# A change to a kernel

A Trainium2 kernel in raw Bass. Each change is traced through the code before it is run; then its result is given, and at the end why.

## The inputs

From the reference program:

~~~python
D_MODEL = 1024
BATCH = 1
SEQ = 1024
DEPTH = 1
CHUNK = 64
Q_BLOCK = 128
HEAD_DIM = D_MODEL // 16
NEG_INF = -1e30
H_A = 4
H_IDX = 4
D_IDX = HEAD_DIM // 2
TOPK_MAX = 256
H_B = 4
CONV_K = 4
H_C = 4
N_PREV_CHUNKS = 8
MAX_REL_PAST = 128
N_REL = CHUNK + MAX_REL_PAST
H_D = 4
DQ_D = HEAD_DIM // 2
W_A = H_A * HEAD_DIM
W_B = H_B * HEAD_DIM
W_C = H_C * HEAD_DIM
W_D = H_D * 2 * DQ_D
W_BRANCH = W_A
N_BRANCH = 4
COL_SIZES = (W_A, W_A, W_A, H_IDX * D_IDX, D_IDX, H_IDX,
             W_B, W_B, W_B, H_B, H_B, W_B,
             W_C, W_C, W_C,
             W_D, W_D, W_D)
C_IN = sum(COL_SIZES)
N_GROUPS = 4
EXPERTS_PER_GROUP = 8
N_EXPERTS = N_GROUPS * EXPERTS_PER_GROUP
TOP_K_INNER = 2
F_EXPERT = D_MODEL // 2
MOE_BLOCK = 128
kernel_name = 'hybrid_gated_dsa_mlstm_band_diffattn_hmoe'
_drawn_inputs = setup_inputs
def setup_inputs(seed: int = 0) -> dict:
    key = jax.random.key(seed)
    ks = jax.random.split(key, 24)
    f32 = jnp.float32
    nl = DEPTH
    def nrm(k, shape, scale):
        return jax.random.normal(k, shape, f32) * scale
    return {
        'x': nrm(ks[0], (BATCH, SEQ, D_MODEL), 1.0),
        'norm_mix_g': 1.0 + nrm(ks[1], (nl, D_MODEL), 0.01),
        'w_in': nrm(ks[2], (nl, D_MODEL, C_IN), D_MODEL ** -0.5),
        'conv_w': nrm(ks[3], (nl, CONV_K, 2 * W_B), CONV_K ** -0.5),
        'conv_b': nrm(ks[4], (nl, 2 * W_B), 0.01),
        'mlstm_i_bias': nrm(ks[5], (nl, H_B), 0.1),
        'mlstm_f_bias': jnp.linspace(3.0, 6.0, H_B, dtype=f32)[None, :] + nrm(ks[6], (nl, H_B), 0.1),
        'mlstm_norm_g': 1.0 + nrm(ks[7], (nl, W_B), 0.01),
        'relpos_bias': nrm(ks[8], (nl, H_C, N_REL), 0.1),
        'diff_lambda': nrm(ks[9], (nl, 4, DQ_D), 0.1),
        'diff_norm_g': 1.0 + nrm(ks[10], (nl, W_D), 0.01),
        'w_branch': nrm(ks[11], (nl, N_BRANCH, W_BRANCH, D_MODEL), W_BRANCH ** -0.5),
        'w_gate': nrm(ks[12], (nl, D_MODEL, N_BRANCH * D_MODEL), D_MODEL ** -0.5),
        'w_out': nrm(ks[13], (nl, D_MODEL, D_MODEL), (N_BRANCH * D_MODEL) ** -0.5),
        'norm_ffn_g': 1.0 + nrm(ks[14], (nl, D_MODEL), 0.01),
        'router_group_w': nrm(ks[15], (nl, D_MODEL, N_GROUPS), D_MODEL ** -0.5),
        'router_group_b': nrm(ks[16], (nl, N_GROUPS), 0.01),
        'router_expert_w': nrm(ks[17], (nl, D_MODEL, N_EXPERTS), D_MODEL ** -0.5),
        'router_expert_b': nrm(ks[18], (nl, N_EXPERTS), 0.01),
        'expert_w1': nrm(ks[19], (nl, N_EXPERTS, D_MODEL, F_EXPERT), D_MODEL ** -0.5),
        'expert_w3': nrm(ks[20], (nl, N_EXPERTS, D_MODEL, F_EXPERT), D_MODEL ** -0.5),
        'expert_w2': nrm(ks[21], (nl, N_EXPERTS, F_EXPERT, D_MODEL), F_EXPERT ** -0.5),
        'final_norm_g': 1.0 + nrm(ks[22], (D_MODEL,), 0.01),
    }
def setup_inputs(seed=0):
    import zlib
    import numpy as np
    out = dict(_drawn_inputs(seed))
    spreads = {}
    factors = {'norm_mix_g': 2.824,
     'conv_b': 27.349,
     'mlstm_i_bias': 64.0,
     'mlstm_norm_g': 45.869,
     'relpos_bias': 8.0,
     'diff_lambda': 4.0,
     'diff_norm_g': 27.688,
     'router_group_b': 31.801,
     'router_expert_b': 11.526,
     'final_norm_g': 31.862,
     'norm_ffn_g': 5.579}
    for name, (base, spread) in spreads.items():
        noise = np.random.default_rng([zlib.crc32(name.encode()), seed]).standard_normal(out[name].shape)
        drawn = base * np.exp(spread * noise) if base else spread * noise
        out[name] = jnp.asarray(drawn.astype(out[name].dtype))
    for name, factor in factors.items():
        out[name] = (out[name] * factor).astype(out[name].dtype)
    return out
~~~

## The kernel

This version passes the check below. Parts that the changes do not touch are left out, as marked.

~~~python
from contextlib import ExitStack
import concourse.bass as bass
from concourse import mybir
F32 = mybir.dt.float32
F32R = mybir.dt.float32r
I32 = mybir.dt.int32
U32 = mybir.dt.uint32
ALU = mybir.AluOpType
ACT = mybir.ActivationFunctionType
AX = mybir.AxisListType
P = 128
SEQ = 1024
DM = 1024
NT = SEQ // P
KC = DM // P
CH = 64
HD = 64
NH = 4
W = NH * HD
# ... lines 20 to 25 left out
BAND = 640
GW = W + 3 * NH
# ... lines 28 to 51 left out
    sem, count = chain
# ... lines 53 to 57 left out
def build(nc, a):
    ctx = ExitStack()
    with ctx:
        first = 16512
        ctx.enter_context(nc.sbuf_tensor("sbuf_room", [P, 207 * 256], F32))
        def sb(name, shape, at_kb, dt=F32):
            return nc.alloc_sbuf_tensor_at(name, shape, dt, offset=first + int(at_kb * KB))
        early = []
        def sem(name):
            return nc.alloc_semaphore(name=name)
        def early_sem(name):
            early.append(sem(name))
# ... lines 70 to 73 left out
        s.sb, s.sem, s.dram = sb, sem, dram
        s.dve_chain, s.act_chain, s.pool_chain = ((sem(n), [0]) for n in ("dve_chain", "act_chain", "pool_chain"))
        s.psum = ctx.enter_context(nc.psum_tensor("psum", [P, 8, 512], F32))
        s.ident = sb("ident", [P, P], 204)
        s.h_hi, s.h_lo = sb("h_hi", [P, KC, SEQ], 0, F32R), sb("h_lo", [P, KC, SEQ], 32, F32R)
        s.q1, s.k1, s.v1 = sb("q1", [P, 2, SEQ], 64), sb("k1", [P, 2, SEQ], 72), sb("v1", [P, NT, W], 80)
        s.vB = sb("vB", [P, NT, NH, HD + 1], 80)
        s.q2, s.k2, s.v2 = sb("q2", [P, 2, SEQ], 88.25), sb("k2", [P, 2, SEQ], 96.25), sb("v2", [P, NT, W], 104.25)
        s.oB = sb("oB", [P, NT, W], 112.25)
# ... lines 83 to 103 left out
        def split_high(act, i):
            act.wait_ge(s.w_in[i % 2], 16 * (i // 2 + 1))
            nc.scalar.activation(s.w_hi[i % 2][:, :, :], s.w[i % 2][:, :, :], ACT.Copy).then_inc(s.w_high_done, 1)
# ... lines 107 to 137 left out
        s.sem = early_sem
        project(nc, a, s)
        attend(nc, a, s)
        s.sem = late_sem = sem
# ... lines 142 to 160 left out
        s.wa = [[sb(f"wa{j}_{q}", [P, 2, 2, FE], (96, 0)[j] + 8 * q) for q in range(4)] for j in range(2)]
        s.wd = [[sb(f"wd{j}_{q}", [P, 2, DM], 128 + 16 * j + 8 * q) for q in range(2)] for j in range(2)]
        s.wa_in = [[sem(f"wa_in{j}_{q}") for q in range(4)] for j in range(2)]
        s.wa_lo = [[sb(f"wa_lo{j}_{q}", [P, 2, 2, FE], (96, 0)[j] + 8 * q, F32R) for q in range(4)] for j in range(2)]
# ... lines 165 to 169 left out
        s.wb_in = [[sem(f"wb_in{j}_{q}") for q in range(2)] for j in range(2)]
# ... lines 171 to 177 left out
        s.sem = fresh_sem
        mix(nc, a, s)
        routing = route(nc, a, s)
        s.sem = late_sem
        expert = experts(nc, a, s)
        combination = combine(nc, a, s)
        with nc.Block() as block:
            @block.sync
            def _(sp):
# ... lines 187 to 190 left out
            def _(pool):
# ... lines 192 to 195 left out
            def _(pe):
# ... lines 197 to 199 left out
            def _(act):
# ... lines 201 to 204 left out
            def _(dve):
# ... lines 206 to 209 left out
def project(nc, a, s):
    sb, sem, psum = s.sb, s.sem, s.psum
# ... lines 212 to 217 left out
    v_buf = [sb(f"v_buf{i}", [P, 2 * W], 187.25 + 2 * i) for i in range(2)]
# ... lines 219 to 231 left out
    kt = sb("kt", [P, NT, W], 147.25)
# ... lines 233 to 246 left out
    s.gainB, s.gainD = sb("gainB", [P, W], 197.25), sb("gainD", [P, W], 198.25)
# ... lines 248 to 283 left out
        kind, slot = (0, i - T_QC) if i < T_QA else (1, i - T_QA)
        return s.spill[kind, :, slot * SEQ:(slot + 1) * SEQ]
    with nc.Block() as block:
        @block.sync
        def _(sp):
# ... lines 289 to 319 left out
            for t in range(NT):
                sp.wait_ge(tok_taken, 2 * NT + t + 1)
                for kind in range(2):
                    at = 4 * SEQ + t * W
                    sp.dma_start(s.spill[1 - kind, :, at:at + W], v_buf[t % 2][:, kind * W:(kind + 1) * W]
# ... lines 325 to 339 left out
        def _(pool):
            pool.memset(eps[:, :], EPS).then_inc(eps_ready, 1)
            pool.memset(s.ident[:, :], 0.0).then_inc(ident_ready, 1)
            pool.wait_ge(ident_ready, 1)
            pool.affine_select(out=s.ident[:, :], in_=s.ident[:, :], compare_op=ALU.not_equal, fill=1.0,
# ... lines 345 to 369 left out
        def _(act):
            link = chained(act, s.act_chain)
            def h_out(t):
                for q in range(2):
                    act.wait_ge(xT_ready, 2 * t + q + 1)
                    nc.scalar.activation(s.h_hi[:, 4 * q:4 * q + 4, t * P:(t + 1) * P],
                                         psum[:, (2 * t + q) % 4, :].rearrange("p (c n) -> p c n", n=P),
                                         ACT.Copy).then_inc(h_high, 1)
            def tok_out(t):
                act.wait_ge(tok_ready, t + 1)
                nc.scalar.activation(s.g12[:, t, :], psum[:, 4 + t % 4, W:GW], ACT.Copy)
                nc.scalar.activation(s.oB[:, t, :], psum[:, 4 + t % 4, 0:W], ACT.Copy).then_inc(tok_taken, 1)
            act.wait_ge(eps_ready, 1)
            link(nc.scalar.activation(rstd[:, NT - 1:NT], eps[:, 0:1], ACT.Sqrt))
            for t in range(NT + 4):
# ... lines 385 to 393 left out
                if t == 1:
                    for q in range(2):
                        act.wait_ge(w12_in[q], 16)
                        nc.scalar.activation(w12_hi[:, 4 * q:4 * q + 4, :], w12[:, 4 * q:4 * q + 4, :],
                                             ACT.Copy).then_inc(w12_high, 1)
# ... lines 399 to 416 left out
            def v_high(c):
                act.wait_ge(wv_in, 16 * (c + 1))
                for q in range(4):
                    nc.scalar.activation(wv_hi[:, 2 * q:2 * q + 2, :], wv[:, 2 * q:2 * q + 2, :],
                                         ACT.Copy).then_inc(wv_high, 1)
            v_high(0)
            for n in range(4):
                s.after_tile(act, n // 2)
                nc.scalar.activation(idx_qk[:, n // 2, (n % 2) * 512:(n % 2 + 1) * 512], psum[:, n, :],
                                     ACT.Copy).then_inc(idx_proj_taken, 1)
            s.split_high(act, 2)
            n = 0
            for b in idx_blocks:
                for h in range(NH):
# ... lines 431 to 440 left out
                    if n % 3 == 2:
                        t = n // 3
                        act.wait_ge(tok_ready, NT + t + 1)
                        nc.scalar.activation(s.vB[:, t, :, 0:HD],
                                             psum[:, t % 4, 0:W].rearrange("p (h d) -> p h d", d=HD), ACT.Copy)
                        nc.scalar.activation(s.v2[:, t, :], psum[:, t % 4, W:2 * W], ACT.Copy).then_inc(tok_taken, 1)
                    n += 1
            act.wait_ge(gate_cols, 1)
            nc.scalar.activation(s.a_tok[:, :, :], psum[:, 4, 0:NT * NH].rearrange("p (t h) -> p t h", h=NH),
                                 ACT.Copy).then_inc(gate_cols_taken, 1)
# ... lines 451 to 453 left out
            def tile_out(i):
# ... lines 455 to 464 left out
                nc.scalar.activation(dst, psum[:, bank:bank + 2, :].rearrange("p a b -> p (a b)"),
                                     ACT.Copy).then_inc(proj_taken, 1)
# ... lines 467 to 471 left out
            def v_out(t):
# ... lines 473 to 475 left out
                nc.scalar.activation(v_buf[t % 2][:, :], psum[:, t % 4, :], ACT.Copy).then_inc(tok_taken, 1)
# ... lines 477 to 485 left out
            for n in range(NT // 2):
                act.wait_ge(prep_ready, n + 2)
                nc.scalar.activation(kt[:, 2 * n:2 * n + 2, :].rearrange("p t n -> p (t n)"),
                                     psum[:, n % 2, :], ACT.Copy).then_inc(prep_taken, 1)
# ... lines 490 to 504 left out
        def _(dve):
# ... lines 506 to 707 left out
        def _(pe):
# ... lines 709 to 720 left out
            def turn(t):
                pe.wait_ge(normed, t + 1)
                for q in range(2):
# ... lines 724 to 726 left out
                    for c in range(4):
                        ins = nc.tensor.transpose(psum[:, n % 4, c * P:(c + 1) * P],
                                                  xs[:, t, (4 * q + c) * P:(4 * q + c + 1) * P], s.ident[:, :])
# ... lines 730 to 741 left out
            for g in range(2):
                for t in range(NT):
                    ins = nc.tensor.transpose(psum[0:NH, 4 + 2 * g + t // 4, (t % 4) * P:(t % 4 + 1) * P],
                                              s.g12[:, t, NH * (g + 1):NH * (g + 2)], s.ident[:, :])
# ... lines 746 to 749 left out
            def b_ends():
# ... lines 751 to 754 left out
                for t in range(NT):
                    ins = nc.tensor.transpose(psum[:, 3, (NT + t) * NH:(NT + t + 1) * NH],
                                              s.negm[:, t * P:(t + 1) * P], s.ident[0:NH, 0:NH])
                ins.then_inc(prep_ready, 1)
            def b_keys(n):
# ... lines 760 to 763 left out
                for q in range(4):
                    b, c = 2 * n + q // 2, q % 2
                    ins = nc.tensor.transpose(psum[:, n % 2, q * P:(q + 1) * P],
                                              s.k1[:, c, b * P:(b + 1) * P], s.ident[:, :])
# ... lines 768 to 863 left out
            for g in range(2):
                for t in range(NT):
                    at = (g * NT + t) * NH
                    ins = nc.tensor.transpose(psum[:, 4, at:at + NH], rows[g][:, t * P:(t + 1) * P],
                                              s.ident[0:NH, 0:NH])
# ... lines 869 to 885 left out
def attend(nc, a, s):
    sb, sem, psum = s.sb, s.sem, s.psum
    pbuf = [sb(f"pbuf{i}", [P, SEQ], 139.25 + 4 * i) for i in range(4)]
    pt = [sb(f"pt{i}", [P, 512], 155.25 + 2 * i) for i in range(4)]
    sq = sb("sq", [P, NT * NH, HD], 163.25)
    bias = sb("bias", [P, NH, BAND], 112.25)
    mask01 = sb("mask01", [P, 3 * P], 202)
    zeros = sb("zeros", [CAP, DM], 191.25)
    gate_out = [sb(f"gate_out{i}", [P, 512], 187.25 + 2 * i) for i in range(2)]
    s.yT_again = yT_again = [sb("yT_again0", [P, 2, SEQ], 80), sb("yT_again1", [P, 2, SEQ], 72)]
    s.yA = sb("yA", [P, 2, SEQ], 112.25)
    out_of = {"C": s.q1, "A": s.yA}
    q_of = {"B": s.q1, "D": s.q2, "C": s.q1, "A": s.q2}
    k_of = {"B": s.k1, "D": s.k2, "C": s.k1, "A": s.k2}
    gainD, lam = s.gainD, s.lam
    stat = sb("stat", [P, 4, 8], 205.125)
    sums = sb("sums", [P, 2, NH, 2], 205.25)
    inv = sb("inv", [P, NH], 205.375)
    ms = sb("msD", [P, NT * NH], 205.625)
    eps = sb("eps2", [P, 1], 205.875)
    far_of = {"q": sb("q_far", [P, 2, 512], 163.25), "k": sb("k_far", [P, 2, 512], 167.25)}
    far_in = sem("far_in")
    bias_in = sem("bias_in")
    scores_ready, stats_ready, exp_done = sem("scores_ready"), sem("stats_ready"), sem("exp_done")
    diff_ready, pt_ready, pt_copied = sem("diff_ready"), sem("pt_ready"), sem("pt_copied")
    pv_done, out_normed = sem("pv_done"), sem("out_normed")
    squares_summed, roots, y_ready = sem("squares_summed"), sem("roots"), s.y_ready
    gain_ready, band_ready = s.gain_ready, sem("band_ready")
    aneg_ready, mask_ready = sem("aneg_ready"), sem("mask_ready")
    zeros_ready, zeros_stored, gate_taken = sem("zeros_ready"), sem("zeros_stored"), sem("gate_taken")
# ... lines 916 to 921 stand in the diff
    b_units = [(b, h) for b in range(NT) for h in range(NH)]
    units = [(kind, b, h) for kind in "DCA" for b, h in b_units]
    NU = len(units)
    def keys(kind, b):
        k0 = max(0, b - BAND // P + 1) if kind == "C" else 0
        return k0, b + 1 - k0
    def slots(u):
        return (0, 1) if units[u][0] == "D" else (u % 2,)
    def bufs(u):
        return (2 * (u % 2), 2 * (u % 2) + 1) if units[u][0] == "D" else (u % 4,)
    def before(u, of):
        mine = set(of(u))
        return max((v for v in range(u) if mine & set(of(v))), default=None)
    groups = []
    for u, (kind, b, h) in enumerate(units):
        together = 1 if kind == "D" else 2
        if u % together:
            continue
        k0, nk = keys(kind, b)
        for g0 in range(0, nk, 4):
            for r in range(together):
                groups.append((u + r, g0, min(4, nk - g0), g0 + 4 >= nk))
        if u % NB == Y_AT.get(kind):
            groups += [({"D": "B", "C": "D"}[kind], g, 4, False) for g in range(4)]
    ready_after = {g[0]: i + 1 for i, g in enumerate(groups)}
    pv_after, _m = {}, 0
    for g in groups:
        if not isinstance(g[0], str):
            _m += 1
            pv_after[g[0]] = _m
    copied_by = {g[0]: i + 1 for i, g in enumerate(groups) if isinstance(g[0], str)}
    BURST = 3 * KC
    def gates_before(u):
        return BURST * u if u <= NB else BURST * NB + BURST // 2 * (u - NB)
    burst_after = {u: gates_before(u + 1) // BURST - 1 for u in range(NU) if gates_before(u + 1) % BURST == 0}
    def unit_of(t):
        return 2 * t if t <= NB // 2 else NB + 4 * (t - NB // 2)
    high_at = {unit_of(t - 1) + (1 if t <= NB // 2 else 2): NTT + t for t in range(2, NGT)}
    low_at = {unit_of(t - 1) + (2 if t <= NB // 2 else 4): NTT + t for t in range(2, NGT)}
# ... lines 961 to 963 left out
    for kind, _, _ in units:
        n_exp.append(n_exp[-1] + (2 if kind == "D" else 1))
# ... lines 966 to 971 left out
    with nc.Block() as block:
        @block.sync
        def _(sp):
            def bring(kind, done):
# ... lines 976 to 979 left out
                dst = s.v1 if kind == "C" else s.v2
# ... lines 981 to 986 left out
            for k in range(2 * NGT):
# ... lines 988 to 1001 left out
                for n, at in ((0, 12), (1, 41)):
                    if k == at:
                        sp.wait_ge(pt_copied, copied_by["BD"[n]])
# ... lines 1005 to 1008 left out
                if k == 54:
                    sp.wait_ge(out_normed, 2 * NT)
# ... lines 1011 to 1021 left out
        def _(pool):
# ... lines 1023 to 1033 left out
        def _(act):
            link = chained(act, s.act_chain)
            def gate_store(k):
# ... lines 1037 to 1039 left out
                nc.scalar.activation(gate_out[k % 2][:, :], psum[:, 7, :], ACT.Copy).then_inc(gate_taken, 1)
            at, m = [0], [0]
            def copy_group():
                what, g0, ng, last = groups[at[0]]
                act.wait_ge(pt_ready, at[0] + 1)
                src = psum[:, 4 + at[0] % 2, 0:ng * P]
                if isinstance(what, str):
                    c, t0 = g0 % 2, g0 // 2 * 4
                    dst = k_of[what][:, c, t0 * P:(t0 + 4) * P]
                else:
                    dst = pt[m[0] % 4][:, 0:ng * P]
                    if m[0] >= 4:
                        act.wait_ge(pv_done, m[0] - 3)
                    m[0] += 1
                nc.scalar.activation(dst, src, ACT.Copy).then_inc(pt_copied, 1)
                at[0] += 1
            def copy_strings():
                while at[0] < len(groups) and isinstance(groups[at[0]][0], str):
                    copy_group()
            def exp(u):
                kind, b, h = units[u]
                wd = keys(kind, b)[1] * P
                act.wait_ge(stats_ready, n_exp[u] + 1)
                buf = pbuf[bufs(u)[0]][:, 0:wd]
                nc.scalar.activation(buf, buf, ACT.Exp, bias=stat[:, u % 4, 0:1], scale=-1.0,
                                     accum_out=sums[:, b % 2, h, 0:1]).then_inc(exp_done, 1)
            def scale(u):
                wd = keys(*units[u][0:2])[1] * P
                buf = pbuf[bufs(u)[0]][:, 0:wd]
                act.wait_ge(inv_ready, u - NB + 1)
                nc.scalar.activation(buf, buf, ACT.Copy, scale=stat[:, u % 4, 6:7]).then_inc(scaled, 1)
            for u in range(NB + 1):
                if u < NB:
                    kind, b, h = units[u]
                    wd = keys(kind, b)[1] * P
                    prev = before(u, bufs)
                    if prev is not None:
                        act.wait_ge(pt_ready, ready_after[prev])
                    if h == 0 and u // NH >= 2:
                        act.wait_ge(out_normed, u // NH - 1)
                    act.wait_ge(stats_ready, n_exp[u] + 1)
                def diff_exp(r):
                    nc.scalar.activation(pbuf[bufs(u)[r]][:, 0:wd], slot_cols(r, wd), ACT.Exp,
                                         bias=stat[:, u % 4, 2 + r:3 + r], scale=DI ** -0.5,
                                         accum_out=sums[:, b % 2, h, r:r + 1]).then_inc(exp_done, 1)
                if u < NB:
                    diff_exp(0)
                while u and (isinstance(groups[at[0]][0], str) or groups[at[0]][0] < u):
                    copy_group()
                if u < NB:
                    act.wait_ge(stats_ready, n_exp[u] + 2)
# ... lines 1091 to 1096 stand in the diff
                exp(u)
            for u in (NB, NB + 1):
                scale(u)
            for u in range(NB, NU, 2):
                if u == NB + 6:
                    act.wait_ge(squares_summed, 1)
                    act.wait_ge(aneg_ready, 1)
                    nc.scalar.activation(ms[:, :], ms[:, :], ACT.Sqrt, bias=eps[:, 0:1],
                                         scale=1.0 / HD).then_inc(roots, 1)
                copy_group()
                copy_group()
                if u + 2 < NU:
                    exp(u + 2)
                    exp(u + 3)
                if keys(*units[u][0:2])[1] > 4:
                    copy_group()
                    copy_group()
                if u + 2 < NU:
                    scale(u + 2)
                    scale(u + 3)
                gate_store(burst_after[u + 1])
                copy_strings()
                for v in (u + 2, u + 3):
                    if v in high_at:
                        s.split_high(act, high_at[v])
                if u == NU - 4:
                    act.wait_ge(mix_in, 64)
                    nc.scalar.activation(s.wb_hi[0][:, :, :, :], s.wb[0][:, :, :, :], ACT.Copy).then_inc(wb_split, 1)
        @block.vector
        def _(dve):
# ... lines 1127 to 1133 stand in the diff
                                          ).then_inc(out_normed, 1)
# ... lines 1135 to 1143 stand in the diff
                dve.wait_ge(exp_done, 2 * v + 2)
                link(nc.vector.reciprocal(stat[:, v % 4, 4:5], sums[:, b % 2, h, 1:2]))
                link(nc.vector.scalar_tensor_tensor(out=stat[:, v % 4, 5:6], in0=stat[:, v % 4, 4:5],
                                                    scalar=sums[:, b % 2, h, 0:1], in1=lam[:, 4:5],
                                                    op0=ALU.mult, op1=ALU.mult))
                p0, p1 = (pbuf[k][:, 0:wd] for k in bufs(v))
                nc.vector.scalar_tensor_tensor(out=p0, in0=p1, scalar=stat[:, v % 4, 5:6], in1=p0,
                                               op0=ALU.mult, op1=ALU.add).then_inc(diff_ready, 1)
            def maxima(u):
                _, b, h = units[u]
                wd = width(b)
                for r in range(2):
                    dve.wait_ge(scores_ready, 2 * u + r + 1)
                    link(nc.vector.memset(psum[0:CH, 2 * r + (wd - CH) // 512, (wd - CH) % 512:
                                               (wd - CH) % 512 + CH], NEG))
                    link(nc.vector.reduce_max(stat[:, u % 4, r:r + 1], slot_cols(r, wd), AX.X))
                    nc.vector.tensor_scalar(stat[:, u % 4, 2 + r:3 + r], stat[:, u % 4, r:r + 1],
                                            -DI ** -0.5, None, ALU.mult).then_inc(stats_ready, 1)
            def masked(u):
                kind, b, h = units[u]
                wd = keys(kind, b)[1] * P
                dve.wait_ge(scores_ready, NB + u + 1)
                dve.wait_ge(pt_ready, ready_after[before(u, bufs)])
                if kind == "C":
                    dve.wait_ge(band_ready, 1)
                    add = bias[:, h, BAND - wd:BAND]
                elif b < 2:
                    dve.wait_ge(mask_ready, 1)
                    add = mask01[:, b * P:b * P + wd]
# ... lines 1173 to 1179 left out
            def inverse(u):
                _, b, h = units[u]
                dve.wait_ge(exp_done, n_exp[u + 1])
                nc.vector.reciprocal(stat[:, u % 4, 6:7], sums[:, b % 2, h, 0:1]).then_inc(inv_ready, 1)
            def more(u):
                heads = q_of["D"][:, :, :].rearrange("p c (n d) -> p (c n) d", d=HD)
                h = u % NH
                if u == NB + 2:
                    link(nc.vector.tensor_tensor(sq[:, :, :], heads, heads, ALU.mult))
                elif u == NB + 3:
                    nc.vector.tensor_reduce(out=ms[:, :], in_=sq[:, :, :], axis=AX.X, op=ALU.add
                                            ).then_inc(squares_summed, 1)
                elif u == NB + 8:
                    dve.wait_ge(roots, 1)
                    link(nc.vector.reciprocal(ms[:, :], ms[:, :]))
                    link(nc.vector.tensor_tensor(heads, heads, ms[:, :].unsqueeze(2).to_broadcast([P, NT * NH, HD]),
                                                 ALU.mult))
                elif u == NB + 9:
                    yy = q_of["D"][:, :, :].rearrange("p c (t n) -> p c t n", n=P)
                    nc.vector.tensor_tensor(yy, yy, gainD[:, :].rearrange("p (c n) -> p c n", c=2).unsqueeze(2)
                                            .to_broadcast([P, 2, NT, P]), ALU.mult).then_inc(y_ready, 1)
                else:
                    s.select(link, early_selects.get(u, 3) if u < NB else 2 if u < 2 * NB or h == 0 else 1)
            for u in range(NB):
                if u:
                    differ(u - 1)
                maxima(u)
                if u in low_at:
                    s.split_low(dve, low_at[u])
                more(u)
                if u in norm_at:
                    norm(norm_at[u])
            differ(NB - 1)
            for u in range(NB, NU, 2):
                masked(u)
# ... lines 1215 to 1225 stand in the diff
            nc.vector.tensor_tensor(s.wb_lo[0][:, :, :, :], s.wb[0][:, :, :, :],
                                    s.wb_hi[0][:, :, :, :].bitcast(F32), ALU.subtract)
            norm(3 * NT - 1)
        @block.tensor
        def _(pe):
            def head(x, h, t0, n):
                r = HD * (h % 2)
                return x[r:r + HD, h // 2, t0 * P:(t0 + n) * P]
            def score(first, count):
                kind, b, h = units[first]
                k0, nk = keys(kind, b)
                if kind == "D" and (b, h) == (4, 0):
                    pe.wait_ge(far_in, 64)
                if first == NB:
                    pe.wait_ge(c_in, 48)
                if first == 2 * NB:
                    pe.wait_ge(a_in, 48)
                places = [(u, r, slot) for u in range(first, first + count) for r, slot in enumerate(slots(u))]
                for c0 in range(0, nk * P, 512):
                    c1 = min(nk * P, c0 + 512)
                    for u, r, slot in places:
                        h, prev = units[u][2], before(u, slots)
                        if c0 == 0 and prev is not None:
                            if units[prev][0] == "D":
                                pe.wait_ge(exp_done, n_exp[prev] + (r + 1 if kind == "D" else 2))
                            else:
                                pe.wait_ge(stats_ready, n_exp[prev + 1])
                        q, k, q0 = q_of[kind], k_of[kind], 0
                        if kind == "D":
                            row, rows = DI * (2 * (h % 2) + r), DI
                            if c0:
                                q, k, q0, row = far_of["q"], far_of["k"], 512, (row + HD) % P
                        else:
                            row, rows = HD * (h % 2), HD
                        ins = nc.tensor.matmul(psum[:, 2 * slot + c0 // 512, 0:c1 - c0],
                                               q[row:row + rows, h // 2, b * P - q0:(b + 1) * P - q0],
                                               k[row:row + rows, h // 2, k0 * P + c0 - q0:k0 * P + c1 - q0],
# ... lines 1263 to 1294 stand in the diff
                    half, k, r = g // BURST % 2, n // 3, n % 3
                    if g % (2 * BURST) == 0:
                        pe.wait_ge(s.w_low_done, NTT + t + 1)
                    if n == 0 and g:
                        pe.wait_ge(gate_taken, g // BURST)
                    w, x = ((s.w_hi[t % 2], s.h_hi), (s.w_hi[t % 2], s.h_lo), (s.w_lo[t % 2], s.h_hi))[r]
                    ins = nc.tensor.matmul(psum[:, 7, :], w[:, k, :], x[:, k, half * 512:(half + 1) * 512],
                                           start=(n == 0), stop=(n == BURST - 1))
                    if n == BURST - 1:
                        ins.then_inc(s.gate_ready, 1)
            score(0, 1)
            gate(0, BURST // 2)
            waiting, weighed = [], [0]
            def weigh_waiting():
# ... lines 1309 to 1315 stand in the diff
                    ins = nc.tensor.transpose(psum[:, 4 + i % 2, j * P:(j + 1) * P],
                                              pbuf[bufs(what)[0]][:, (g0 + j) * P:(g0 + j + 1) * P], s.ident[:, :])
                ins.then_inc(pt_ready, 1)
            def pair(i):
                u = groups[i][0]
                part = BURST // 3
# ... lines 1322 to 1327 stand in the diff
                    turn(i + r)
                weigh_waiting()
                gate(gates_before(u) + part, part)
                if not groups[i][3]:
                    for r in range(2):
                        pe.wait_ge(pt_copied, i + 2 + r - 1)
                        turn(i + 2 + r)
                    waiting.append(i)
                    weigh_waiting()
                    i += 2
                waiting.append(i)
                gate(gates_before(u) + 2 * part, part)
            for i, (what, g0, ng, last) in enumerate(groups):
                if isinstance(what, str):
                    weigh_waiting()
                    pe.wait_ge(pt_copied, i - 1)
                    if g0 == 0:
                        pe.wait_ge(y_ready, "BD".index(what) + 1)
                    c, t0 = g0 % 2, g0 // 2 * 4
                    for t in range(4):
                        ins = nc.tensor.transpose(psum[:, 4 + i % 2, t * P:(t + 1) * P],
                                                  q_of[what][:, c, (t0 + t) * P:(t0 + t + 1) * P], s.ident[:, :])
                    ins.then_inc(pt_ready, 1)
                    continue
                kind, b, h = units[what]
                if kind != "D":
                    if g0 == 0 and h % 2 == 0:
                        pair(i)
# ... lines 1356 to 1378 stand in the diff
    sb, sem, psum = s.sb, s.sem, s.psum
    order = "BDCA"
    raw = {"A": s.yA, "B": s.yT_again[0], "C": s.q1, "D": s.yT_again[1]}
    y_hi = {n: sb("y_hi" + n, [P, 2, SEQ], 8 * i, F32R) for i, n in enumerate(order)}
    y_lo = {n: sb("y_lo" + n, [P, 2, SEQ], 32 + 8 * i, F32R) for i, n in enumerate(order)}
    wb = s.wb
    wb_lo, wb_hi = s.wb_lo, s.wb_hi
    NG_IN = 5
    gate = [sb(f"gate{i}", [P, SEQ], (160, 164, 168, 176, 180)[i]) for i in range(NG_IN)]
    prod = [sb(f"prod{i}", [P, SEQ], 184 + 4 * i) for i in range(2)]
    mixT = sb("mixT", [P, NT, KC, P], 96)
    s.mix_lo = mix_lo = sb("mix_lo", [P, NT, KC, P], 96, F32R)
    s.mix_hi = mix_hi = sb("mix_hi", [P, NT, KC, P], 128, F32R)
    w_out = sb("w_out", [P, KC, DM], 64)
    s.w_out_lo, s.w_out_hi = sb("w_out_lo", [P, KC, DM], 64, F32R), sb("w_out_hi", [P, KC, DM], 0, F32R)
    w_high, w_low, w_out_in = sem("wo_high"), sem("wo_low"), sem("w_out_in")
    halves = [(h, k) for h in range(2) for k in range(0, KC, 2)]
    gate_in = [sem(f"gate_in{i}") for i in range(NG_IN)]
    wb_in = [sem(f"wbr_in{i}") for i in range(2)]
    y_high, y_low, wb_high, wb_low = sem("y_high"), sem("y_low"), sem("wb_high"), sem("wb_low")
    up_ready, sig_ready, up_used = sem("up_ready"), sem("sig_ready3"), sem("up_used")
    mixed, mix_high, mix_low = (sem(n) for n in ("mixed", "mix_high", "mix_low"))
    def out_part(t, h, k):
        cols = slice(h * 512, (h + 1) * 512)
        for i, (x, w) in enumerate(((mix_hi, s.w_out_hi), (mix_hi, s.w_out_lo), (mix_lo, s.w_out_hi))):
            ins = nc.tensor.matmul(psum[:, 2 * (t % 2) + h, :], x[:, t, k, :], w[:, k, cols],
                                   start=(k == 0 and i == 0), stop=(k == KC - 1 and i == 2))
        return ins
    s.out_part = out_part
    pieces = [(n, k, h) for n in order for h in range(2) for k in range(2)]
    steps = [(d, m) for d in range(KC) for m in range(4)]
    with nc.Block() as block:
        @block.sync
        def _(sp):
            def load_gate(c):
                d, m = steps[c]
                sp.dma_start(gate[c % NG_IN][:, :], s.gate_pre[d * 4 + "ABCD".index(order[m])]
# ... lines 1416 to 1436 left out
        def _(pe):
# ... lines 1438 to 1453 left out
            for n, (h, k0) in enumerate(halves):
                pe.wait_ge(w_low, n + 1)
                for t in range(2):
                    if n == 0:
                        pe.wait_ge(up_used, 4 * KC - 3 + t)
                    for k in range(k0, min(k0 + 2, KC - 1)):
# ... lines 1460 to 1463 left out
        def _(act):
            def high_b(d):
                if d >= 2:
                    act.wait_ge(wb_in[d % 2], 16 * (d // 2))
                nc.scalar.activation(wb_hi[d % 2][:, :, :, :], wb[d % 2][:, :, :, :], ACT.Copy).then_inc(wb_high, 1)
            def high_mix(d):
                act.wait_ge(mixed, d + 1)
                nc.scalar.activation(mix_hi[:, :, d, :], mixT[:, :, d, :], ACT.Copy).then_inc(mix_high, 1)
            def high_w(n):
# ... lines 1473 to 1475 left out
                nc.scalar.activation(s.w_out_hi[:, k:k + 2, cols], w_out[:, k:k + 2, cols], ACT.Copy).then_inc(w_high, 1)
            for n, k, h in pieces:
                cols = slice(h * 512, (h + 1) * 512)
                nc.scalar.activation(y_hi[n][:, k, cols], raw[n][:, k, cols], ACT.Copy).then_inc(y_high, 1)
            high_b(1)
            for c, (d, m) in enumerate(steps):
# ... lines 1482 to 1491 left out
                nc.scalar.activation(gate[c % NG_IN][:, :], gate[c % NG_IN][:, :], ACT.Sigmoid).then_inc(sig_ready, 1)
# ... lines 1493 to 1497 left out
        def _(dve):
# ... lines 1499 to 1519 left out
            for c, (d, m) in enumerate(steps):
# ... lines 1521 to 1528 left out
                nc.vector.tensor_tensor(prod[m > 0][:, :], up, gate[c % NG_IN][:, :], ALU.mult).then_inc(up_used, 1)
# ... lines 1530 to 1547 left out
def route(nc, a, s):
    sb, sem, psum = s.sb, s.sem, s.psum
# ... lines 1550 to 1637 left out
    def scalar(act):
# ... lines 1639 to 1642 left out
        def turned(t):
            for h in range(2):
# ... lines 1645 to 1647 left out
                nc.scalar.activation(xT[t % 2][:, 4 * h:4 * h + 4, :].rearrange("p c n -> p (c n)"),
                                     psum[:, 4 + h, :], ACT.Copy).then_inc(xT_taken, 1)
# ... lines 1650 to 1666 left out
        nc.scalar.activation(s.w_ring[0][:, :], s.wa[0][0][:, :, :, :].rearrange("p c m n -> p (c m n)"),
                             ACT.Copy).then_inc(s.a_high, 1)
    def vector(dve):
        link = chained(dve, s.dve_chain)
        def add(t, h):
# ... lines 1672 to 1674 left out
            half = s.x2[t][:, h * 512:(h + 1) * 512]
            nc.vector.tensor_tensor(half, psum[:, 2 * (t % 2) + h, :], half, ALU.add).then_inc(x2_ready, 1)
# ... lines 1677 to 1803 left out
    def tensor(pe):
# ... lines 1805 to 1816 left out
        def turn(t, h):
# ... lines 1818 to 1820 left out
            for c in range(4):
                k = 4 * h + c
                ins = nc.tensor.transpose(psum[:, 4 + h, c * P:(c + 1) * P],
                                          s.x2[t][:, k * P:(k + 1) * P], s.ident[:, :])
# ... lines 1825 to 1842 left out
        for t in range(2, NT):
            last = t - 1 if t > 2 else 0
# ... lines 1845 to 1853 left out
            for h in range(2):
                turn(last, h)
            project_out(t, 1, (0, 1))
            turned_logits(last)
# ... lines 1858 to 1882 left out
def experts(nc, a, s):
    sb, sem, psum = s.sb, s.sem, s.psum
    wa, wb = s.wa, s.wd
    wa_lo, w_hi, xg, xg_in = s.wa_lo, s.w_ring, s.xg, s.xg_in
    wb_lo = [[sb(f"wb_lo{j}_{q}", [P, 2, DM], 128 + 16 * j + 8 * q, F32R) for q in range(2)] for j in range(2)]
# ... lines 1888 to 1913 left out
    ov = {n: sem("ov_" + n) for n in ("go", "idx", "rows", "weights", "xT", "xT_taken", "up", "glu", "half",
# ... lines 1915 to 1927 left out
    def x_transposes(j):
        for c in range(KC):
            ins = nc.tensor.transpose(psum[:, c // 4, (c % 4) * CAP:(c % 4 + 1) * CAP],
                                      xg[j][:, c * P:(c + 1) * P], s.ident[0:CAP, 0:CAP])
        return ins
    def h_transposes():
        for f in range(FT):
            ins = nc.tensor.transpose(psum[:, 2, f * CAP:(f + 1) * CAP], hid[:, f * P:(f + 1) * P],
                                      s.ident[0:CAP, 0:CAP])
# ... lines 1937 to 1958 left out
    def overflow(eng, body, before=None):
# ... lines 1960 to 1995 left out
    def gpsimd(pool):
# ... lines 1997 to 2000 left out
        def body(i, j, start, last):
# ... lines 2002 to 2024 left out
    def tensor(pe):
# ... lines 2026 to 2066 left out
        def body(i, j, start, last):
# ... lines 2068 to 2076 left out
            if not last:
# ... lines 2078 to 2081 left out
            if not start:
                down(i if j else i - 1, 1 - j, isinstance(i, int) and i * 2 + j == 1, range(1 if last else 2))
# ... lines 2084 to 2086 left out
            if last:
# ... lines 2088 to 2118 left out
    def scalar(act):
        def high_a(i, j, q, used=None, first=False):
# ... lines 2121 to 2124 left out
            nc.scalar.activation(hi_a(j, q, first).rearrange("p c m n -> p (c m n)"),
                                 wa[j][q][:, :, :, :].rearrange("p c m n -> p (c m n)"),
                                 ACT.Copy).then_inc(a_high, 1)
        def high_b(i, j, q, used, end=False):
# ... lines 2129 to 2132 left out
            nc.scalar.activation(dst.rearrange("p f n -> p (f n)"),
                                 wb[j][q][:, :, :].rearrange("p f n -> p (f n)"), ACT.Copy).then_inc(b_high, 1)
        def x_high(i, j, first):
# ... lines 2136 to 2138 left out
            nc.scalar.activation(x_flat(xT_hi[j]), x_banks(), ACT.Copy).then_inc(xT_high, 1)
        def y_end(i):
            act.wait_ge(y_stored[1], i * 16)
            for h in range(2):
                act.wait_ge(b_used, i * 4 + 3 + h)
                half = slice(h * 512, (h + 1) * 512)
                nc.scalar.activation(yo[1][:, half], y_banks(True)[:, h, :], ACT.Copy).then_inc(y_half, 1)
                act.wait_ge(y_half, h + 1)
                act.dma_start(s.ys[(i * 2 + 1) * CAP:(i * 2 + 2) * CAP, half], yo[1][:, half]).then_inc(y_stored[1], 16)
        def y_out(i, j, first):
# ... lines 2149 to 2151 left out
            nc.scalar.activation(yo[j][:, :], y_banks().rearrange("p a b -> p (a b)"),
                                 ACT.Copy).then_inc(y_taken, 1)
            act.wait_ge(y_taken, i * 2 + (j + 1))
            act.dma_start(s.ys[bass.ds((i * 2 + j) * CAP, CAP), :], yo[j][:, :]).then_inc(y_stored[j], 16)
        def body(i, j, start, last):
# ... lines 2157 to 2172 left out
            if not last:
# ... lines 2174 to 2176 left out
            if not (start or last):
                y_out(i if j else i - 1, 1 - j, early)
            act.wait_ge(hT_ready, i * 2 + (j + 1))
            if not (start or last):
                act.wait_ge(b_used, i * 4 + 2 * j)
            nc.scalar.activation(h_flat(hT_of[last][0]), h_bank(), ACT.Copy).then_inc(hT_high, 1)
            if last:
# ... lines 2184 to 2198 left out
        def body(b):
            act.wait_ge(ov["xT"], b + 1)
            nc.scalar.activation(x_flat(xT_ov), x_banks(), ACT.Copy).then_inc(ov["xT_taken"], 1)
# ... lines 2202 to 2204 left out
            nc.scalar.activation(h_flat(hT_ov), h_bank(), ACT.Copy).then_inc(ov["hT_taken"], 1)
            act.wait_ge(ov["y"], b + 1)
            nc.scalar.activation(yo[0][:, :], y_banks().rearrange("p a b -> p (a b)"),
                                 ACT.Copy).then_inc(ov["y_taken"], 1)
# ... lines 2209 to 2211 left out
    def vector(dve):
        def glu(half, value, at=UP):
            nc.vector.tensor_tensor(act_[:, :], psum[0:CAP, at, :], act_[:, :], ALU.mult).then_inc(half, 1)
            dve.wait_ge(half, value)
# ... lines 2216 to 2258 left out
        def body(i, j, start, last):
# ... lines 2260 to 2275 left out
            if not last:
                for q in range(1, 4):
                    low_a(ni, nj, q)
            t_hi, t_lo = hT_of[last]
            if last:
# ... lines 2281 to 2284 left out
            if last:
# ... lines 2286 to 2329 left out
        def body(b):
            dve.wait_ge(ov["glu"], b + 1)
            glu(ov["half"], b + 1).then_inc(ov["hid"], 1)
# ... lines 2333 to 2335 left out
    sb, sem = s.sb, s.sem
# ... lines 2337 to 2445 left out
~~~

## The check

Each version is built for the chip and then run in the instruction-level simulator with its race detector on. The run must end, and the outputs must be finite and agree with the reference within bounds. A version can fail by a data race, a semaphore race, a deadlock, NaN or inf, wrong values, a read of memory that it has not written, or a refusal by the build. The simulator fills memory that was never written with NaN and refuses most reads of bytes that still belong to an earlier tile.

## Change 1, to the kernel above

~~~diff
--- before.py
+++ after.py
@@ -916,6 +916,8 @@
     gate_stored = [sem(f"gate_stored{i}") for i in range(2)]
     yT_stored, c_in, a_in = sem("yT_stored"), sem("c_in"), sem("a_in")
     mix_in, wb_split = sem("mix_in"), sem("wb_split")
+    outT = sb("outT", [P, W], 196)
+    outT_copied, back_ready = sem("outT_copied"), sem("back_ready")
     NB = NT * NH
     Y_AT = {"D": 10, "C": 16}
     scaled, inv_ready = sem("scaled"), sem("inv_ready")
@@ -1091,6 +1093,9 @@
                     diff_exp(1)
                 if u and u - 1 in burst_after:
                     gate_store(burst_after[u - 1])
+                if u and u % NH == 0:
+                    act.wait_ge(pv_done, pv_after[u - 1])
+                    nc.scalar.activation(outT[:, :], psum[:, 6, 0:W], ACT.Copy).then_inc(outT_copied, 1)
                 if u in high_at:
                     s.split_high(act, high_at[u])
             for u in (NB, NB + 1):
@@ -1127,7 +1132,10 @@
             link = chained(dve, s.dve_chain)
             def norm(n):
                 kind, b = units[n * NH][0:2]
-                dve.wait_ge(pv_done, pv_after[n * NH + NH - 1])
+                if kind == "D":
+                    dve.wait_ge(back_ready, n + 1)
+                else:
+                    dve.wait_ge(pv_done, pv_after[n * NH + NH - 1])
                 if kind != "D":
                     nc.vector.tensor_copy(out_of[kind][:, :, b * P:(b + 1) * P],
                                           psum[:, 6, 0:2 * P].rearrange("p (c n) -> p c n", c=2)
@@ -1135,9 +1143,9 @@
                     return
                 link(nc.vector.reciprocal(inv[:, :], sums[:, b % 2, :, 0]))
                 nc.vector.tensor_tensor(token_heads(kind, b),
-                                        psum[:, 6, 0:W].rearrange("p (c h d) -> p c h d", c=2, d=HD),
+                                        psum[:, 6, W:2 * W].rearrange("p (c h d) -> p c h d", c=2, d=HD),
                                         by_head(inv[:, :]), ALU.mult).then_inc(out_normed, 1)
-            norm_at = {NH * n + (4 if n < NT else 6): n for n in range(NU // NH)}
+            norm_at = {NH * n + (5 if n < NT - 1 else 4 if n < NT else 6): n for n in range(NU // NH)}
             def differ(v):
                 _, b, h = units[v]
                 wd = width(b)
@@ -1215,11 +1223,13 @@
                 masked(u + 1)
                 inverse(u)
                 inverse(u + 1)
-                if u in norm_at:
+                if u in norm_at and u > NB:
                     norm(norm_at[u])
                 for v in (u, u + 1):
                     if v in low_at:
                         s.split_low(dve, low_at[v])
+                if u == NB:
+                    norm(NT - 1)
                 for v in (u, u + 1):
                     more(v)
             dve.wait_ge(wb_split, 1)
@@ -1263,32 +1273,42 @@
                                                start=True, stop=True)
                         if c1 == nk * P:
                             ins.then_inc(scores_ready, 1)
-            values = {"D": s.v2, "C": s.v1, "A": s.v2}
+            values = {"C": s.v1, "A": s.v2}
             def weigh(i, m):
                 u, g0, ng, last = groups[i]
                 kind, b, h = units[u]
                 k0, nk = keys(kind, b)
                 n = u // NH
-                if kind != "D":
-                    pe.wait_ge(pt_copied, i + 2)
-                    if h == 0 and g0 == 0:
-                        pe.wait_ge(out_normed, n)
-                    for j in range(ng):
-                        for r in range(2):
-                            ins = nc.tensor.matmul(psum[HD * r:HD * r + HD, 6, h // 2 * P:(h // 2 + 1) * P],
-                                                   values[kind][:, k0 + g0 + j, (h + r) * HD:(h + r + 1) * HD],
-                                                   pt[(m + r) % 4][:, j * P:(j + 1) * P],
-                                                   start=(g0 + j == 0), stop=(g0 + j == nk - 1))
-                    ins.then_inc(pv_done, 2)
-                    return
-                pe.wait_ge(pt_copied, i + 1)
-                if h == 0 and g0 == 0 and n:
+                pe.wait_ge(pt_copied, i + 2)
+                if h == 0 and g0 == 0:
                     pe.wait_ge(out_normed, n)
                 for j in range(ng):
-                    ins = nc.tensor.matmul(psum[:, 6, h * HD:(h + 1) * HD], pt[m % 4][:, j * P:(j + 1) * P],
-                                           values[kind][:, k0 + g0 + j, h * HD:(h + 1) * HD],
-                                           start=(g0 + j == 0), stop=(g0 + j == nk - 1))
-                ins.then_inc(pv_done, 1)
+                    for r in range(2):
+                        ins = nc.tensor.matmul(psum[HD * r:HD * r + HD, 6, h // 2 * P:(h // 2 + 1) * P],
+                                               values[kind][:, k0 + g0 + j, (h + r) * HD:(h + r + 1) * HD],
+                                               pt[(m + r) % 4][:, j * P:(j + 1) * P],
+                                               start=(g0 + j == 0), stop=(g0 + j == nk - 1))
+                ins.then_inc(pv_done, 2)
+            def weigh_two(i, m):
+                _, b, h = units[groups[i][0]]
+                parts = (b + 4) // 4
+                pe.wait_ge(pt_copied, i + 1)
+                if h == 1 and b:
+                    pe.wait_ge(out_normed, b)
+                for j in range(b + 1):
+                    for r in range(2):
+                        ins = nc.tensor.matmul(psum[HD * r:HD * r + HD, 6, h // 2 * P:(h // 2 + 1) * P],
+                                               s.v2[:, j, (h - 1 + r) * HD:(h + r) * HD],
+                                               pt[(m + r * parts + j // 4) % 4][:, j % 4 * P:(j % 4 + 1) * P],
+                                               start=(j == 0), stop=(j == b))
+                ins.then_inc(pv_done, 2 * parts)
+                return 2 * parts
+            def turn_back(b):
+                pe.wait_ge(outT_copied, b + 1)
+                for c in range(2):
+                    ins = nc.tensor.transpose(psum[:, 6, W + c * P:W + (c + 1) * P], outT[:, c * P:(c + 1) * P],
+                                              s.ident[:, :])
+                ins.then_inc(back_ready, 1)
             def gate(first, count):
                 for g in range(first, first + count):
                     t, n = g // (2 * BURST), g % BURST
@@ -1309,7 +1329,7 @@
                 while waiting:
                     i = waiting.pop()
                     weigh(i, weighed[0])
-                    weighed[0] += 1 if units[groups[i][0]][0] == "D" else 2
+                    weighed[0] += 2
             def turn(i):
                 what, g0, ng, last = groups[i]
                 for j in range(ng):
@@ -1322,6 +1342,8 @@
                 if u + 2 < NU:
                     score(u + 2, 2)
                 gate(gates_before(u), part)
+                if u == NB:
+                    turn_back(NT - 1)
                 for r in range(2):
                     pe.wait_ge(pt_copied, i + r - 1)
                     pe.wait_ge(scaled, u + r - NB + 1)
@@ -1356,23 +1378,22 @@
                     continue
                 if i >= 2:
                     pe.wait_ge(pt_copied, i - 1)
-                quarter = BURST // 4
+                half = BURST // 2
                 if g0 == 0:
                     if what + 1 < NB:
                         score(what + 1, 1)
                     else:
                         score(NB, 2)
                     if what:
-                        gate(gates_before(what), 2 * quarter)
+                        gate(gates_before(what), half)
+                    if what and h == 0:
+                        turn_back(b - 1)
                     pe.wait_ge(diff_ready, what + 1)
                 turn(i)
                 if last:
-                    gate(gates_before(what) + 2 * quarter, quarter)
-                weigh_waiting()
-                waiting.append(i)
-                if last:
-                    gate(gates_before(what) + 3 * quarter, quarter)
-                    weigh_waiting()
+                    gate(gates_before(what) + half, half)
+                    if h % 2:
+                        weighed[0] += weigh_two(i, weighed[0])
             weigh_waiting()
             pe.wait_ge(pt_copied, len(groups))
 def mix(nc, a, s):
~~~

### Trace

1. Hunks in order.
- attend setup: new `outT` [128, 256] fp32 at 196 KB; semaphores `outT_copied`, `back_ready`.
- Scalar D loop: at u % 4 == 0 (u = 4..32), a wait on `pv_done`, then bank 6 columns 0:256 are copied to `outT`.
- `norm`: D waits on `back_ready` and reads bank 6 columns 256:512.
- `norm_at`: D norms move to u = 4n+5 for n < 7, and stay at 32 for n = 7.
- Vector C/A loop: norm(7) moves behind the low splits.
- Tensor: D uses `weigh_two` once per head pair, with transposed output; `turn_back` transposes `outT` into bank 6.
- `weighed` always steps by 2 in `weigh_waiting`; `pair` calls `turn_back(7)` at u = 32.
- D main loop: gate quarters become halves, `turn_back(b - 1)` comes at h == 0, and `weigh_two` at odd h on the last group.

2. Space. `outT` spans 196 to 197 KB. Among printed tensors, `zeros` ends at 195.25, `gate_out` at 191.25 and `gainB` starts at 197.25. No printed tensor overlaps while `outT` lives. Allocations in lines 83 to 103, 219 to 231, 233 to 246 and 142 to 160, among others, are left out and cannot be compared. The body of `early_sem` is also partly left out.

3. Layout. `weigh_two` multiplies the stationary `s.v2[:, j, 64 columns]` by moving `pt`, so the output is [d, query]. Rows are 64r + d, columns are (h//2)·128 + query, and the head is 2c + r. Transposing `outT[:, c*P:(c+1)*P]` gives [query, 64r + d] at W + 128c, which is head·64 + d: the order the old D product had. `rearrange("p (c h d) -> p c h d", c=2, d=HD)` therefore picks the right heads.

4. Does the four-slot `pt` ring hold a pair? nk = b + 1, so groups per unit are 1 for b = 0..3 and 2 for b = 4..7; `(b + 4) // 4` gives 1, 1, 1, 1, 2, 2, 2, 2. A pair needs 2 or 4 slots. Key block j of head r sits in slot m + r·parts + j//4, matching the scalar engine's m, which also skips string groups.

5. Can the copy's `act.wait_ge(pv_done, m[0] - 3)` starve, now that increments arrive per pair? At b = 4 the first pair is m = 16..19. Copy 16 wants 13, and `pv_done` is 16 from the earlier blocks. Copy 19 wants 16, also met. The next pair, m = 20, wants 17, and the pair before gives 20. The D total is 16 + 32 = 48 = `pv_after[31]`. The first C copy, m = 48, wants 45. Every wait refers to an earlier pair.

6. First trips. PE unit 0: score(1), turn, gate(12, 12), no weigh. Unit 1: score(2), gate(24, 12), turn, gate(36, 12), then `weigh_two` waits for the copy of unit 1's group. That copy comes in scalar iteration 2 after diff_exp(0) of unit 2, whose scores PE already issued. Vector's differ(1) and maxima(2) need no later PE work. Units 2 and 3 repeat this, and `pv_done` reaches 4.

7. Is there a cycle at block boundary u = 4? Scalar iteration 4: diff_exp(0), copies of unit 3, diff_exp(1), gate_store(3), wait `pv_done` 4, copy to `outT`. PE finished gate burst 3 before `weigh_two(3)`, which needs only the copies above. PE unit 4: score(5) needs unit 4's exps, and gate(96, 12) needs `gate_taken` 4 from gate_store(3). It also needs `w_low_done` for t = 2, from `low_at` at vector iteration 4, which precedes norm(0) at iteration 5. Then `turn_back(0)` gets `outT_copied` 1. Vector iteration 5 has score(5) and then `back_ready` 1. PE's next bank 6 matmul, unit 5, waits `out_normed` 1; differ(5), needed earlier by turn, lies in iteration 6, after norm(0). The order is acyclic.

8. Middle trip, b = 5, u = 20. `turn_back(4)` waits `outT_copied` 5, the fifth copy. norm(4) at iteration 25 would disagree with unit 21, so the count is checked: 4·4 + 5 = 21, not 25. Unit 21 is h = 1 of b = 5 and waits `out_normed` 5, norms 0..4. Agreed. String groups after unit 10 find `waiting` empty, and scalar iteration 11 copies them without needing a later weigh.

9. Last trip, u = 32. Scalar copies unit 31, runs gate_store(31), sees `pv_done` 48, fills `outT`, then goes to exp(32). PE's pair: score(34, 2), then gate(768, 8), which needs `w_low_done` for t = 16, split at vector u = 32. Vector reaches that split after inverse(33), needing exp(33), which follows the `outT` copy. Placing norm(7) before that split would have made vector wait for `turn_back(7)`, which stands after the gate. The changed order puts `norm(NT - 1)` behind it, so this cycle does not exist. `turn_back(7)` also precedes the `scaled` waits. C's first weigh sits in the next pair and waits `out_normed` 8.

10. Do engines meet in bank 6? The Trainium skill's page on PSUM says that different engines may not touch one bank and quadrant at once, even at disjoint columns. PE matmuls finish, then `pv_done`; scalar reads, then `outT_copied`; PE transposes, then `back_ready`; vector reads, then `out_normed`; then PE writes again at h == 1, or C's h == 0. Each handover has a wait, and no two engines hold the bank together.

11. Accumulation bits. The two r streams interleave with separate `start` flags. By the same page a starting matmul clears the bank's bits only in the quadrants it writes. r = 0 writes partitions 0 to 63 and r = 1 writes 64 to 127, so neither clears the other. The second head pair starts only after the first has stopped, and data survives a bit clear.

12. Overwriting `outT`. Its next scalar write waits for `pv_done` from the next block's matmuls, which PE issues after `turn_back`. The TensorE page states that MATMULs complete in program order, so the read is over. All 128 rows and 256 columns of bank 6 are written before the first copy.

13. `sums` and q2. Scalar waits `out_normed` ≥ b − 1 before block b's exps, and norm(b − 2) runs at vector iteration 4b − 3. For block 7, exp(36) overwrites `sums[:, 1]` only after masked(36), behind norm(7) on vector. norm(7) writes q2 before more(34) reads it; the linked instructions and waits between lie partly in left-out lines. PE's D scores from those q2 columns are long done.

14. Operands. `outT` is a [128, 128] SBUF operand with the full identity, as other transposes use. Scalar reads PSUM and writes SBUF; vector's product has one PSUM input. `v2` as stationary with a 64-partition output matches the C and A form. Gate halves 12 + 12 cover BURST = 24.

15. Weighing. No printed line shows a fault. The riskiest access is the threefold reuse of bank 6, closed by `outT_copied`, `back_ready` and `pe.wait_ge(out_normed, b)`. What remains open is whether an unseen tensor occupies 196 KB and whether the semaphore pool has room. The forecast is a pass.

Verdict before the run: it passes the check (chance of passing: 85 in 100).

### Result

The version passed the check.

## Why change 1 passed

A near version deadlocked:

~~~text
DeadlockException: Deadlock detected!
simulate(): machine quiescent with 12 timeline(s) still parked — deadlock:
  Core 0: PE waits for DVE, DVE waits for PE.
  The program has branches, so an instruction said to be still to come may never run.
  Core 0: PE is stuck at I-7709 (EventSemaphore, just before kernel.py:1319): w_low_done (Sem106) is 34 and must be >= 35. DVE I-5690 (TensorTensor, kernel.py:109) would add 1, but comes 2 instructions after I-5686, where DVE is stuck; 15 more instructions would add to it.
[cut]
~~~

From that version to this one:

~~~diff
--- before.py
+++ after.py
@@ -1224,9 +1224,11 @@
                 inverse(u)
                 inverse(u + 1)
-                if u in norm_at:
+                if u in norm_at and u > NB:
                     norm(norm_at[u])
                 for v in (u, u + 1):
                     if v in low_at:
                         s.split_low(dve, low_at[v])
+                if u == NB:
+                    norm(NT - 1)
                 for v in (u, u + 1):
                     more(v)
~~~

The tightest place is the hand-over from D to C at u = 32. There PE runs `score(u + 2, 2)`, then `gate(gates_before(u), part)`, and only then `turn_back(NT - 1)`. `gates_before(32)` is 24·32 = 768, so t = 768 // 48 = 16 and the gate waits for `NTT + 17` on `w_low_done`. The seventeenth count comes from `s.split_low(dve, low_at[v])` at vector u = 32, since `unit_of(15) + 2` = 32.

The near version ran `norm(7)` before that split. `norm(7)` waits for `back_ready` 8, which `turn_back(7)` posts after the gate, so each engine waited for the other. The message fits: `w_low_done` is 34 and must be at least 35 (so NTT is 18), and the missing increment, I-5690, comes 2 instructions after I-5686, where DVE is stuck. I-5686 is likely the `back_ready` wait; the part of the message printed here does not name it.

Here `if u in norm_at and u > NB:` skips the early call, and `if u == NB:` runs `norm(NT - 1)` after the splits. Vector then supplies the 35th count, the gate proceeds, and `turn_back(7)` releases the norm. The rule is in-order waiting on each engine; it comes from the code and the message.

The trace in hindsight. The forecast was right. Step 9 decided it: it takes `gate(768, 8)`, t = 16 and the split at vector u = 32, and describes the very cycle the near run reported. Recounted, the other figures hold: parts 1,1,1,1,2,2,2,2; a `pv_done` total of 16 + 32 = 48; norm(4) at iteration 21; `outT` at 196 to 197 KB. Step 13 rested partly on left-out lines, since `token_heads` is not printed, and step 2 could not compare allocations in left-out lines. The pass settles both doubts for the simulator, and the semaphore count for the build; a chip run is not run.

To carry over. When a vector step gains a wait on a PE instruction, list what PE waits for before that instruction and check that the vector engine issues those increments first, especially in the trip where one loop hands over to the next.
